# A change to a kernel

A Trainium2 kernel in raw Bass. Each change is traced through the code before it is run; then its result is given, and at the end why.

## The inputs

From the reference program:

~~~python
D_MODEL = 1024
BATCH = 1
SEQ = 512
DEPTH = 1
HEAD_DIM = 64
ATTN_HEADS = 8
ATTN_W = ATTN_HEADS * HEAD_DIM
CONV_W = 256
MEM_HEADS = 4
MEM_W = MEM_HEADS * HEAD_DIM
MIX_W = ATTN_W + CONV_W + MEM_W
N_MEM = 256
DILATED_PATTERNS = ((128, 1), (512, 4), (2048, 16))
ROPE_THETA = 500000.0
ROT_DIM = HEAD_DIM // 4
CONV_K = 31
FFN_CONV_K = 3
D_FF = 2816
IN_COLS = 3 * ATTN_W + 2 * CONV_W + MEM_W
SPLITS = (ATTN_W, 2 * ATTN_W, 3 * ATTN_W, 3 * ATTN_W + 2 * CONV_W)
NORM_EPS = 1e-6
NEG_INF = -1e30
DEPTH_2 = 2
FOX_HEADS = 8
NSA_HEADS = 8
NSA_KV_HEADS = 2
NSA_GROUP = NSA_HEADS // NSA_KV_HEADS
CMP_BLOCK = 32
CMP_STRIDE = 16
CMP_HIDDEN = 4 * HEAD_DIM
SEL_BLOCK = 64
SEL_TOPK = 16
WINDOW = 512
Q_BLOCK = 128
ROPE_DIM = HEAD_DIM // 4
D_FF_2 = 4 * D_MODEL
RMS_EPS = 1e-6
FORGET_BIAS_INIT = 3.0
FORCE_SCORE = 1e6
NEG_BIG = -1e30
FOX_W = FOX_HEADS * HEAD_DIM
NSA_W = NSA_HEADS * HEAD_DIM
KV_W = NSA_KV_HEADS * HEAD_DIM
D_IN = sum(SPLITS_2)
def setup_inputs(seed=0):
    out = dict(first_inputs(seed))
    for name, value in second_inputs(seed + 1).items():
        if name != "x":
            out[name + "_2"] = value
    return out
def setup_inputs(seed=0):
    import zlib
    import numpy as np
    out = dict(_drawn_inputs(seed))
    spreads = {}
    factors = {'mix_norm_g': 6.98,
     'mem_norm_g': 8.0,
     'q_norm_g': 8.0,
     'k_norm_g': 8.0,
     'mq_norm_g': 8.0,
     'mk_norm_g': 8.0,
     'conv_dw_b': 4.167,
     'conv_ln_g': 6.126,
     'conv_ln_b': 7.287,
     'ffn_norm_g': 3.717,
     'ffn_dw_b': 3.722,
     'norm_mix_2': 7.44,
     'b_forget_2': 5.378,
     'cmp_pos_2': 8.0,
     'cmp_b1_2': 8.0,
     'cmp_b2_2': 8.0,
     'norm_mlp_2': 3.831,
     'norm_final_2': 2.867}
    for name, (base, spread) in spreads.items():
        noise = np.random.default_rng([zlib.crc32(name.encode()), seed]).standard_normal(out[name].shape)
        drawn = base * np.exp(spread * noise) if base else spread * noise
        out[name] = __import__('jax').numpy.asarray(drawn.astype(out[name].dtype))
    for name, factor in factors.items():
        out[name] = (out[name] * factor).astype(out[name].dtype)
    return out
~~~

## The kernel

This version passes the check below. Parts that the changes do not touch are left out, as marked.

~~~python
import numpy as np
import concourse.bass as bass
from concourse import mybir
from contextlib import ExitStack
P = 128
S = 512
D = 1024
DC = D // P
HD = 64
NMEM = 256
CONV_K, CONV_W = 31, 256
HALO = CONV_K // 2
FF1, FF2 = 2816, 4096
LAYERS = 2
CMP_LEN, CMP_STEP = 32, 16
NCMP = (S - CMP_LEN) // CMP_STEP + 1
EPS = 1e-6
BIG = 1e30
TT = S // P
RING = 3
# ... lines 21 to 45 left out
def build(nc, xT, memT, positions, wstream, params, fconst, bconst, lncount, trig2, out):
# ... lines 47 to 50 left out
    with ctx:
# ... lines 52 to 55 left out
        def sem(name):
            return ctx.enter_context(nc.semaphore(name))
        w_raw = at("w_raw", [RING, 1024], f32, 0)
        w_hi = at("w_hi", [RING, 1024], f32r, 12 * KIB)
        w_lo = at("w_lo", [RING, 1024], f32r, 24 * KIB)
# ... lines 61 to 64 left out
        T = R + 88 * KIB
# ... lines 66 to 129 left out
        hid_hi = at("hid_hi", [16, S], f32r, R)
        hid_lo = at("hid_lo", [16, S], f32r, R + 32 * KIB)
        sq = at("sq", [2, S], f32, T)
        rt = at("rt", [S], f32, T + 4 * KIB)
        ri = at("ri", [S], f32, T + 6 * KIB)
        tmp = at("tmp", [3, S], f32, T + 8 * KIB)
        t1 = at("t1", [S], f32, T + 14 * KIB)
        acc = t1
# ... lines 138 to 142 left out
        yout = at("yout", [DC, S], f32, 52 * KIB)
        Q = T + 16 * KIB
# ... lines 145 to 148 left out
        bc = at("bc", [5 * P + 4 * 248 + 8 * P], bf16, Q)
# ... lines 150 to 157 left out
        ident, rot, headmean, mean1024, mean256 = (fc[:, i * P:(i + 1) * P] for i in range(5))
# ... lines 159 to 161 left out
        identb, causal = bc[:, 0:P], bc[:, P:5 * P]
        cmask = bc[:, 5 * P:5 * P + 4 * 248].rearrange("p (t n) -> p t n", t=4)
        headsel = bc[:, 5 * P + 4 * 248:].rearrange("p (h n) -> p h n", h=8)
        def pcol(name, i=0, n=1):
            a = PAR[name][0] + i
            return par[:, a:a + n]
        ps = [ctx.enter_context(nc.psum_tensor(f"bank{i}", [P, S], f32)) for i in range(8)]
        w_loaded = [sem(f"w_loaded{i}") for i in range(RING)]
        wake_set, zero_set, w_rounded, w_split, blocks_done = sem("wake_set"), sem("zero_set"), sem("w_rounded"), sem("w_split"), sem("blocks_done")
        x_loaded = [sem(f"x_loaded{n}") for n in range(4)]
        mem_loaded, par_loaded, mask_loaded, pos_loaded, lnc_loaded = (
            sem(n) for n in ("mem_loaded", "par_loaded", "mask_loaded", "pos_loaded", "lnc_loaded"))
        norm_sq, norm_sum, norm_rt, norm_hi, norm_lo = (
            sem(n) for n in ("norm_sq", "norm_sum", "norm_rt", "norm_hi", "norm_lo"))
        par_early, fc_loaded, norm_cols = sem("par_early"), sem("fc_loaded"), sem("norm_cols")
        norm_acc, norm_ri, norm_row = sem("norm_acc"), sem("norm_ri"), sem("norm_row")
        csc_kept, trig_scaled = sem("csc_kept"), sem("trig_scaled")
        rope_split, rot_rounded = sem("rope_split"), sem("rot_rounded")
        rs_kept, rs_applied, rope_in, gated = sem("rs_kept"), sem("rs_applied"), sem("rope_in"), sem("gated")
        act_took, dve_took, dve_chain, act_chain = (
            sem(n) for n in ("act_took", "dve_took", "dve_chain", "act_chain"))
        qk_sq, qk_sum, qk_var, qk_rt, qk_ri, qk_wide, qk_row, qk_raw, qk_final, rope_sum = (
            sem(n) for n in ("qk_sq", "qk_sum", "qk_var", "qk_rt", "qk_ri", "qk_wide", "qk_row", "qk_raw", "qk_final",
                             "rope_sum"))
        rotated, roped, v_turned, v_kept = sem("rotated"), sem("roped"), sem("v_turned"), sem("v_kept")
        trig_angle, trig_filled, trig_packed, trig_ready = (
            sem(n) for n in ("trig_angle", "trig_filled", "trig_packed", "trig_ready"))
        norm_gx, w1_took, w1_kept, w1_folded = sem("norm_gx"), sem("w1_took"), sem("w1_kept"), sem("w1_folded")
        scored, row_min, row_exp, row_sum, p_scaled, p_turned, p_kept, pv_done = (
            sem(n) for n in ("scored", "row_min", "row_exp", "row_sum", "p_scaled", "p_turned", "p_kept",
                             "pv_done"))
        conv_taps, ln_sum, ln_centred, ln_sq, ln_rt, ln_full, ln_hi, ln_lo = (
            sem(n) for n in ("conv_taps", "ln_sum", "ln_centred", "ln_sq", "ln_rt", "ln_full", "ln_hi", "ln_lo"))
        ln_ri, ln_row = sem("ln_ri"), sem("ln_row")
        o_hi, o_lo = sem("o_hi"), sem("o_lo")
        ff_lin, ff_silu, ff_full, ff_sq, ff_hi, ff_lo = (
            sem(n) for n in ("ff_lin", "ff_silu", "ff_full", "ff_sq", "ff_hi", "ff_lo"))
        mix_full, mix_rounded, mix_split = sem("mix_full"), sem("mix_rounded"), sem("mix_split")
        fg_turned, fg_abs, fg_exp, fg_log, fg_cum, fg_parts = (
            sem(n) for n in ("fg_turned", "fg_abs", "fg_exp", "fg_log", "fg_cum", "fg_parts"))
        cmp_full, cmp_out, cmp_biased, cmp_rot, cmp_kept = (
# ... lines 203 to 208 stand in the diff
                 "gg": "act", "add": "dve", "fg": "dve", "fu": "dve", "cp": "dve", "kz": "act",
                 "gate": "act", "qr": "dve", "kr": "dve", "cmp": "act", "w1": "w1", "sig": "dve",
                 "fox": "dve", "nsa": "dve", "relu": "dve"}
        def tile(kind, i, block, n, bank=None):
            who = TAKER[kind]
            taken[who] += 1
            tiles.append((kind, i, block, n, len(tiles) % 4 if bank is None else bank, who, taken[who]))
            return len(tiles) - 1
        IN1 = []
        for n, (kind, i) in enumerate(IN1_ORDER):
            IN1.append(tile(kind, i, B_IN1 + n, 1, n if n < 4 else (n - 4) % 3))
        QK = {t: e for e, t in enumerate(t for t in IN1 if tiles[t][0] in ("q", "k", "qm", "km"))}
        ROPE = {t: n for n, t in enumerate(t for t in IN1 if tiles[t][0] in ("q", "k"))}
        TURNED = {t: n for n, t in enumerate(t for t in IN1 if tiles[t][0] in ("v", "vm"))}
        def tokens(t):
            return NMEM if tiles[t][0] in ("km", "vm") else S
        OUT1 = [tile("add", m, B_OUT1 + m, 1) for m in range(DC)]
        UP1 = [tile(("fg", "fu")[i % 2], i // 2, B_UP1 + i, 1) for i in range(44)]
        DN1 = [tile("add", m, B_DOWN1 + DOWN1_BLOCKS * m, DOWN1_BLOCKS) for m in range(DC)]
# ... lines 228 to 231 left out
        LIN = []
        for l in range(LAYERS):
            o = B_L + l * LAYER_BLOCKS
            ph = {"in": [tile(k, i, o + IN2 + n, 1) for n, (k, i) in enumerate(HEAD2)]}
            for n, four in enumerate(TURN2):
                c = o + TURNS + 6 * n
                ph["in"].append(tile("w1", n, c, 4, 7))
                ph["in"] += [tile(k, i, c + (1, 2, 4, 5)[m], 1) for m, (k, i) in enumerate(four)]
            ph["cmp"] = [t for t in ph["in"] if tiles[t][0] == "w1"]
            ph["gates"] = [tile("sig", n, o + GATES + n, 1, 3) for n in range(16)]
            ph["mix"] = [[tile(k, m, o + BOTH + m, 1, 2 * (m % 3) + n) for n, k in enumerate(("fox", "nsa"))]
                         for m in range(DC)]
            ph["out"] = [tile("add", m, o + OUT2 + m, 1) for m in range(DC)]
            for half in range(2):
                u = o + UPDOWN + 32 * half
                ph[f"up{half}"] = [tile("relu", i, u + i, 1) for i in range(16)]
                ph[f"down{half}"] = [tile("add", m, u + 16 + 2 * m, 2) for m in range(DC)]
            LIN.append(ph)
        def idx_of_rope(t):
            return tiles[t][1] + (4 if tiles[t][0] == "kr" else 0)
        def filled(t):
            return tiles[t][2] + tiles[t][3]
        def took(t):
# ... lines 255 to 260 stand in the diff
            return (DC - 2) * n + max(n - 2, 0)
        NORM_AFTER = {2: OUT1, 3: DN1, 4: LIN[0]["out"], 5: LIN[0]["down1"], 6: LIN[1]["out"], 7: LIN[1]["down1"]}
        SCALED = {}
        for t in IN1[0:4] + UP1 + [t for ph in LIN for t in ph["in"] if tiles[t][0] in ("gate", "kz", "cmp", "v")]:
            SCALED[t] = len(SCALED) + 1
        NORM_G = {0: "mix_g", 1: "mem_g", 2: "ffn_g", 3: "norm_mix0", 4: "norm_mlp0", 5: "norm_mix1",
                  6: "norm_mlp1", 7: "norm_final"}
        U1 = ([("b1", 2 * p + r, t) for p in range(4) for t in range(TT) for r in range(2)]
              + [("mem", 2 * p + r, t) for p in range(2) for t in range(TT) for r in range(2)])
# ... lines 270 to 279 left out
        def width(u):
            kind, _, t = units[u][:3]
# ... lines 282 to 300 left out
        def group_output(u):
            _, h, t = units[u][:3]
# ... lines 303 to 314 left out
        def _(sp):
            sp.dma_start(w_raw[:, 0, :], wstream[0]).then_inc(w_loaded[0], 16)
            for n in range(4):
                sp.dma_start(x[:, 2 * n:2 * n + 2, :], xT[:, 2 * n:2 * n + 2, :]).then_inc(x_loaded[n], 16)
            for s in range(1, RING):
                sp.dma_start(w_raw[:, s, :], wstream[s]).then_inc(w_loaded[s], 16)
            sp.dma_start(mem_x[:, :, :], memT).then_inc(mem_loaded, 16)
            def load(slot, b, unsplit_before=False):
                if unsplit_before:
                    sp.wait_ge(blocks_done, b + (1 - RING))
                else:
                    sp.wait_ge(w_split, b + (1 - RING))
                sp.dma_start(w_raw[:, slot, :], wstream[b]).then_inc(w_loaded[slot], 16)
            for b in range(RING, SINES_AT):
                load(b % RING, b)
            sp.wait_ge(trig_packed, 1)
            sp.wait_ge(trig_filled, 2)
            for n, full in enumerate((sin1, cos1)):
                for row in (0, 8, 64, 72):
                    sp.dma_start(full[row:row + 8, :].rearrange("f (a j) -> f a j", a=16),
                                 trig[:, n, :]).then_inc(trig_ready, 16)
            for n, (b0, b1) in enumerate(RUNS):
                b0 = max(b0, SINES_AT)
                if n:
                    load(b0 % RING, b0, unsplit_before=True)
                    b0 += 1
                with sp.Fori(0, (b1 - b0) // RING) as turn:
                    for j in range(RING):
                        load((b0 + j) % RING, turn * RING + (b0 + j))
                for b in range(b0 + (b1 - b0) // RING * RING, b1):
                    load(b % RING, b)
                if b1 < NBLOCKS:
# ... lines 347 to 352 stand in the diff
                pool.wait_ge(w_loaded[slot], loads * 16)
                if not first:
                    pool.wait_ge(blocks_done, b + (1 - RING))
                nc.gpsimd.tensor_tensor(w_hi[:, slot, :], w_raw[:, slot, :], zeros,
                                        ALU.add).then_inc(w_rounded, 1)
                pool.wait_ge(w_rounded, b + 1)
                nc.gpsimd.tensor_tensor(w_lo[:, slot, :], w_raw[:, slot, :], w_hi[:, slot, :].bitcast(f32),
                                        ALU.subtract).then_inc(w_split, 1)
            nc.gpsimd.memset(zero[:, :], 0.0).then_inc(zero_set, 1)
            nc.gpsimd.memset(cos1[:, :], 1.0).then_inc(trig_filled, 1)
            nc.gpsimd.memset(sin1[:, :], 0.0).then_inc(trig_filled, 1)
            zeros = bass.AP(zero[:, :].tensor, zero[:, :].offset, [zero[:, :].ap[0], [0, 1024]])
            pool.wait_ge(zero_set, 1)
            for s in range(RING):
                split(s, 1, s, first=True)
            def split_run(b0, b1):
                with pool.Fori(0, (b1 - b0) // RING) as turn:
# ... lines 370 to 373 left out
            for n, (b0, b1) in enumerate(RUNS):
                split_run(b0, b1)
                if b1 < NBLOCKS:
                    with pool.Fori(0, 4) as turn:
                        for j in range(6):
                            slot, loads = (b1 + j) % RING, turn * 2 + ((b1 + j) // RING + 1)
                            if j in (0, 3):
                                pool.wait_ge(w_loaded[slot], loads * 16)
                                pool.wait_ge(w_split, turn * 6 + (b1 + j))
                                pool.sem_inc(w_rounded, 1)
                                pool.sem_inc(w_split, 1)
# ... lines 385 to 387 left out
        def _(pe):
            last_on_bank = {}
            def linear(t, hi, lo, cols_, chunks, ready=None, first_chunk=0, last=True, base=0, part=None):
                kind, i, block_, n, bank, _, _ = tiles[t]
                c0, c1 = part or (0, chunks)
                if c0 == 0:
                    if bank in last_on_bank:
                        pe.wait_ge(*took(last_on_bank[bank]))
                    last_on_bank[bank] = t
                for c in range(c0, c1):
                    b_, j = block_ + (c + base) // 8, (c + base) % 8
                    if j == 0 or c == 0:
                        pe.wait_ge(w_split, b_ + 1)
                    if ready is not None:
                        pe.wait_ge(ready[0], ready[1] + c + 1)
                    wh, wl = w_hi[:, b_ % RING, j * P:(j + 1) * P], w_lo[:, b_ % RING, j * P:(j + 1) * P]
                    a_h, a_l = hi[:, first_chunk + c, 0:cols_], lo[:, first_chunk + c, 0:cols_]
                    nc.tensor.matmul(ps[bank][:, 0:cols_], wh, a_h, start=c == 0, stop=False)
                    nc.tensor.matmul(ps[bank][:, 0:cols_], wh, a_l, start=False, stop=False)
# ... lines 407 to 412 stand in the diff
                pe.wait_ge(w_split, b_ + 1)
                for c in range(4 * q, 4 * q + 4):
                    rows, j = slice(64 * (c % 2), 64 * (c % 2) + 64), c % 4
                    mm = nc.tensor.matmul(ps[bank][rows, kv * 256:(kv + 1) * 256], cmp_g[:, kv, c, :],
                                          w_raw[:, b_ % RING, j * 256:(j + 1) * 256], start=c < 2, stop=c >= 14)
                mm.then_inc(blocks_done, 1)
            def fold_w1(l, kv):
                pe.wait_ge(w1_kept, 2 * l + kv + 1)
                for f in range(2):
                    a_ = P + (2 * kv + f) * 2 * NCMP
                    mm = nc.tensor.matmul(ps[4][:, a_:a_ + 2 * NCMP], w1sum[:, f * P:(f + 1) * P], fold,
                                          start=True, stop=True)
                mm.then_inc(w1_folded, 1)
            def norm_rows(n):
                pe.wait_ge(norm_acc, adds_before(n + 1))
                if n == 2:
                    pe.wait_ge(qk_final, len(QK))
                else:
                    pe.wait_ge(norm_rt, n)
                nc.tensor.matmul(ps[7][:, :], mean1024, acc[:, :], start=True, stop=True).then_inc(norm_sum, 1)
            def norm_mean_half(n, part, cols_=S):
                last = (DC - 1) % 2
                if part == 0:
                    pe.wait_ge(norm_acc, adds_before(n) + DC - 2)
                    if n == 1:
                        pe.wait_ge(rs_kept, 1)
                    elif n:
                        pe.wait_ge(norm_rt, n)
                else:
                    pe.wait_ge(norm_sq, DC * (n + 1))
                src = (sq if n != 1 else sqm)[:, last, :] if part else (acc if n != 1 else accm)[:, :]
                for t in range(cols_ // P):
                    mm = nc.tensor.matmul(ps[7][:, t:t + 1], src[:, t * P:(t + 1) * P], mean1024[:, 0:1],
                                          start=part == t == 0, stop=part == 1 and t == cols_ // P - 1)
                return mm
# ... lines 448 to 456 stand in the diff
                    col = ri[:, t:t + 1]
                    mm = nc.tensor.matmul(ps[7][:, t * P:(t + 1) * P], bass.AP(col.tensor, col.offset, [col.ap[0], [0, P]]),
                                          ident, start=True, stop=True)
                mm.then_inc(norm_row, 1)
            def linear_pair(ta, tb, ready, n=None):
                for c in range(DC):
                    linear(ta, hn_hi, hn_lo, S, DC, ready, part=(c, c + 1))
                    linear(tb, hn_hi, hn_lo, S, DC, part=(c, c + 1))
                    if n is not None and c == 3:
                        norm_rows(n)
            def turn_tile(src, bank, n, rows=P):
                for t in range(n):
                    mm = nc.tensor.transpose(ps[bank][:, t * rows:(t + 1) * rows], src[0:rows, t * P:(t + 1) * P],
                                             ident[0:rows, 0:rows])
                return mm
            def rotate(n, src, cols_=S):
# ... lines 473 to 476 left out
                nc.tensor.matmul(ps[5][:, 0:cols_], rot, src, start=True, stop=True).then_inc(rotated, 1)
# ... lines 478 to 481 left out
            def scores(i, u0, freed, n=2):
                kind = units[i][0]
                for u in range(i, i + n):
                    _, h, t = units[u][:3]
# ... lines 486 to 494 left out
                for u in range(i, i + n):
                    _, h, t = units[u][:3]
# ... lines 497 to 507 left out
                    mm = nc.tensor.matmul(s_bank(u)[:, 0:w], q_, k_, start=kind != "fox", stop=True)
                    mm.then_inc(scored, 1)
            def turn(j, u0):
                for u in (j, j + 1):
# ... lines 512 to 514 left out
                    for c in range(width(u) // P):
                        mm = nc.tensor.transpose(ps[4 + u % 2][:, c * P:(c + 1) * P],
                                                 prow[:, u % 4, c * P:(c + 1) * P], ident)
                    mm.then_inc(p_turned, 1)
            def values(j):
                kind, _, t = units[j][:3]
# ... lines 521 to 524 left out
                for c in range(n):
                    for u in (j, j + 1):
# ... lines 527 to 532 left out
                        mm = nc.tensor.matmul(ps[6][rows, 0:P], v_, pT[:, u % 4, c * P:(c + 1) * P],
                                              start=c == 0, stop=c == n - 1)
                mm.then_inc(pv_done, 1)
            def group_values(j):
# ... lines 537 to 542 left out
                for c in range(t2 + 1):
                    for r in range(2):
# ... lines 545 to 550 left out
                        else:
                            mm = nc.tensor.matmul(ps[6][rows, P:2 * P], v_, held[:, 2 + r, c * P:(c + 1) * P],
                                                  start=False, stop=kind == "fox" and c == t2)
                if kind == "win":
                    for r in range(2):
                        mm = nc.tensor.matmul(ps[6][HD * r:HD * r + HD, 0:2 * P], vbd[:, r, (h % 4) * HD:(h % 4 + 1) * HD],
# ... lines 557 to 615 left out
            def conv_mean():
                pe.wait_ge(conv_taps, 2 * CONV_K)
                for c in range(2):
                    mm = nc.tensor.matmul(ps[3][:, :], mean256, conv_acc[:, c, :], start=c == 0, stop=c == 1)
# ... lines 620 to 657 left out
            for i in range(len(IN1) + 2):
# ... lines 659 to 686 left out
                if 0 <= i - 1 < len(IN1):
                    t = IN1[i - 1]
                    w = tokens(t)
                    if t in QK:
# ... lines 691 to 693 left out
                        for c in range(w // P):
                            mm = nc.tensor.matmul(ps[4][:, 2 * c:2 * c + 2], sq[:, QK[t] % 2, c * P:(c + 1) * P],
# ... lines 696 to 731 left out
            for l in range(LAYERS):
# ... lines 733 to 751 left out
                for i in range(len(jobs) + 2):
# ... lines 753 to 788 left out
                    if i == 7:
                        pe.wait_ge(fg_log, l + 1)
                        for t in range(TT):
                            mm = nc.tensor.matmul(ps[4][0:8, t * P:S], lf[:, t, :], tri[:, 0:S - t * P],
                                                  start=t == 0, stop=t == TT - 1)
                        mm.then_inc(fg_cum, 1)
                    if i == 15:
                        pe.wait_ge(*took(ph["cmp"][1]))
                        for g in range(2):
                            for f in range(2):
                                mm = nc.tensor.matmul(ps[4][:, g * NCMP:(g + 1) * NCMP], pcol(f"w2_k{l}", f * P, P),
# ... lines 800 to 806 left out
                    if i == 25:
                        pe.wait_ge(*took(ph["cmp"][3]))
                        pe.wait_ge(v_kept, v_done)
                        for g in range(2):
                            for f in range(2):
                                mm = nc.tensor.matmul(ps[6][0:NCMP, g * HD:(g + 1) * HD],
                                                      hidc[:, 1, f, g * NCMP:(g + 1) * NCMP],
                                                      pcol(f"w2_v{l}", f * HD, HD), start=f == 0, stop=f == 1)
                        mm.then_inc(cmp_out, 1)
# ... lines 816 to 818 left out
                for m in range(DC):
                    fox_, nsa_ = ph["mix"][m]
                    if m >= 2:
                        linear(fox_, ya_hi, ya_lo, S, 4, last=False)
                    if m == 0:
                        pe.wait_ge(o_lo, outputs_before(u1))
                    linear(nsa_, yn_hi, yn_lo, S, 4, base=4)
                first, second = ph["out"][0:2]
                linear(first, mx_hi, mx_lo, S, DC, (mix_split, DC * l), part=(0, 6))
                linear(second, mx_hi, mx_lo, S, DC, part=(0, 2))
                linear(first, mx_hi, mx_lo, S, DC, (mix_split, DC * l), part=(6, DC))
                linear(second, mx_hi, mx_lo, S, DC, part=(2, DC))
                for t in ph["out"][2:]:
                    linear(t, mx_hi, mx_lo, S, DC)
                for half in range(2):
                    up = ph[f"up{half}"]
                    if half == 0:
                        linear_pair(up[0], up[1], (norm_lo, DC * (4 + 2 * l)), 4 + 2 * l)
                    for t in up[2 * (1 - half):]:
# ... lines 838 to 852 stand in the diff
            act.dma_start(par[:, 0:EARLY], params[:, 0:EARLY]).then_inc(par_early, 16)
            act.dma_start(fc[:, :], fconst).then_inc(fc_loaded, 16)
            def norm_first(n, src, hi):
                for c in range(DC):
                    if n == 0 and c % 2 == 0:
                        act.wait_ge(x_loaded[c // 2], 16)
                    if n == 0 and c == 0:
                        act.wait_ge(par_early, 16)
                    A(hi[:, c, :], src[:, c, :], ACT.Identity, scale=pcol(NORM_G[n], c)).then_inc(norm_hi, 1)
                    if n == 0 and c % 2 == 1:
                        if c > 1:
                            act.wait_ge(norm_lo, c - 1)
                        A(ps[5][:, :], src[:, c, :], ACT.Identity, scale=pcol(NORM_G[n], c)).then_inc(norm_gx, 1)
            def norm_first_squares(n, src):
                for c in range(DC):
                    if n == 0 and c >= 3:
                        act.wait_ge(norm_acc, c - 2)
                    elif n and c >= 2:
                        act.wait_ge(norm_acc, (DC - 2) * n + max(c - 2, 1))
                    A(first_sq(c) if n == 0 else mem_sq(c), src[:, c, :], ACT.Square).then_inc(norm_sq, 1)
            def norm_first_root(n, cols_=S):
                act.wait_ge(norm_sum, n + 1)
                A(rt[:, 0:cols_ // P], ps[7][:, 0:cols_ // P], ACT.Sqrt, bias=pcol("eps")).then_inc(norm_rt, 1)
            def norm(n, src):
                for c in range(DC):
                    act.wait_ge(dve_took, tiles[NORM_AFTER[n][c]][6])
                    if c >= 2:
                        act.wait_ge(norm_acc, adds_before(n) + max(c - 2, 1))
                    else:
                        act.wait_ge(norm_sum, n)
# ... lines 883 to 888 stand in the diff
                    A(hn_hi[:, c, :], x[:, c, :], ACT.Identity, scale=pcol(NORM_G[n], c)).then_inc(norm_hi, 1)
                    if c >= 2:
                        act.wait_ge(norm_acc, adds_before(n) + max(c - 2, 1))
                    else:
                        act.wait_ge(norm_sum, n)
                    A(sq[:, c % 2, :], x[:, c, :], ACT.Square).then_inc(norm_sq, 1)
                act.wait_ge(norm_sum, n + 1)
                A(rt[:, :], ps[7][:, :], ACT.Sqrt, bias=pcol("eps")).then_inc(norm_rt, 1)
            def exp_row(u):
                kind, w = units[u][0], width(u)
                act.wait_ge(row_min, u + 1)
                src = srow[:, u % 4, :] if kind == "b1" else s_bank(u)[:, 0:w]
                k = col_of(u)
                ins = A(exponentials(u), src, ACT.Exp, scale=-1.0, bias=cols[:, 0, k:k + 1], accum_out=cols[:, 1, k:k + 1])
                if kind not in GATED:
                    ins.then_inc(row_exp, 1)
                else:
                    ins.then_inc(row_sum, 1)
                    act.wait_ge(row_sum, sum(1 for v in units[:u + 1] if v[0] in GATED))
                    _, h, t = units[u][:3]
# ... lines 909 to 973 left out
            for i in range(len(IN1) + 1):
# ... lines 975 to 990 left out
                if i < len(IN1):
                    t = IN1[i]
                    kind, idx, _, _, bank = tiles[t][:5]
# ... lines 994 to 1022 left out
                if 1 <= i:
# ... lines 1024 to 1026 left out
                    if t in QK:
                        e, n8 = QK[t], 2 * w // P
                        q_like = kind in ("q", "qm")
                        half = slice(8 * (e % 2), 8 * (e % 2) + n8)
# ... lines 1031 to 1037 left out
                        col = cols[:, 1, half]
# ... lines 1039 to 1058 left out
            for j in range(22 + 1):
                for k in range(2):
                    if j < 22:
# ... lines 1062 to 1066 left out
                        A(yrow[:, (2 * j + k) % 4, :], ps[tiles[t][4]][:, :], ACT.Identity, scale=pcol("ffn_w", 3 * ch + 1),
                          bias=pcol("ffn_b", ch)).then_inc(ff_lin, 1)
# ... lines 1069 to 1076 left out
            for l in range(LAYERS):
# ... lines 1078 to 1081 left out
                for i in range(len(jobs) + 1):
                    if i < len(jobs):
                        t = jobs[i]
                        kind, idx, _, _, bank = tiles[t][:5]
# ... lines 1086 to 1089 left out
                        src = ps[bank]
# ... lines 1091 to 1118 left out
                    if i >= 2 and tiles[jobs[i - 2]][0] == "w1" and tiles[jobs[i - 2]][1] % 2:
# ... lines 1120 to 1124 left out
                        for f in range(2):
                            a_ = P + (2 * kv + f) * 2 * NCMP
                            A(hidc[:, kv, f, :], ps[4][:, a_:a_ + 2 * NCMP], ACT.Gelu_apprx_tanh,
                              bias=pcol(f"b1_{'kv'[kv]}{l}", f)).then_inc(w1_took, 1)
# ... lines 1129 to 1137 left out
                norm_ahead(4 + 2 * l, ph["out"])
                for half in range(2):
                    for i, t in enumerate(ph[f"up{half}"]):
                        n = 22 + 32 * l + 16 * half + i
                        act.wait_ge(*took(t))
                        act.wait_ge(ff_lo, n - 1)
                        if half and i == 0:
                            act.wait_ge(blocks_done, filled(ph["down0"][-1]))
# ... lines 1146 to 1156 stand in the diff
            chain = [0]
            def link(ins):
                chain[0] += 1
                ins.then_inc(dve_chain, 1)
                dve.wait_ge(dve_chain, chain[0])
            def norm_add(n, c, cols_=S):
                dve.wait_ge(norm_sq, DC * n + c + 1)
                if c > 1:
                    dve.wait_ge(norm_acc, adds_before(n) + c - 1)
                run, q_ = (accm, sqm) if n == 1 else (acc, sq)
                V.tensor_tensor(run[:, 0:cols_], q_[:, 0, 0:cols_] if c == 1 else run[:, 0:cols_],
                                first_sq(c) if n == 0 else mem_sq(c) if n == 1 else q_[:, c % 2, 0:cols_],
                                ALU.add).then_inc(norm_acc, 1)
            def norm_inverse(n, cols_=S):
                dve.wait_ge(norm_rt, n + 1)
                V.reciprocal(ri[:, 0:cols_ // P], rt[:, 0:cols_ // P]).then_inc(norm_ri, 1)
            def norm_factor(n):
                dve.wait_ge(norm_rt, n + 1)
                V.reciprocal(rs[:, :], rt[:, :]).then_inc(rs_kept, 1)
            def scale(t):
# ... lines 1177 to 1188 stand in the diff
                    V.scalar_tensor_tensor(out=lo[:, c, :], in0=src[:, c, :], scalar=pcol(NORM_G[n], c),
                                           in1=hi[:, c, :].bitcast(f32), op0=ALU.mult, op1=ALU.subtract).then_inc(norm_lo, 1)
            def norm_columns(n, cols_=S):
                a, b = (0, TT) if n == 0 else (TT, TT + cols_ // P)
                dve.wait_ge(norm_rt, n + 1)
                V.tensor_scalar(cols[:, 3, a:b], ps[7][:, 0:b - a], EPS, EPS, ALU.add, ALU.mult)
                V.reciprocal(cols[:, 2, a:b], rt[:, 0:b - a]).then_inc(norm_cols, 1)
            taps = [0]
            def conv_tap():
# ... lines 1198 to 1202 left out
                src, w = conv_in[:, c, k:k + S], pcol("conv_w", c * CONV_K + k)
                run = ps[3][:, :]
                if k == 0:
                    dve.wait_ge(*took(IN1[2 * c]))
# ... lines 1207 to 1263 left out
            def write_output(j, hi, lo, n):
                dve.wait_ge(pv_done, outputs_before(j) + 1)
                src = ps[6][:, 0:n]
                if len(hi.shape) == 3:
                    src = src.rearrange("p (h n) -> p h n", n=P)
# ... lines 1269 to 1281 left out
            def attend(u0, un, gate_tiles):
# ... lines 1283 to 1296 left out
                for g in range(1, 17):
# ... lines 1298 to 1302 left out
                    dve.wait_ge(blocks_done, filled(gate_tiles[g - 1]))
                    V.tensor_tensor(sg[:, g - 1, :], ps[3][:, :], rs[:, :], ALU.mult).then_inc(dve_took, 1)
                    if g < 16:
                        minima(j + 4)
                        minima(j + 6)
                    if g == 1 or units[j - 4][0] == "win":
                        write_output(j - 4, *group_output(j - 4), 2 * P)
                    if g < 16:
                        scale_rows(j + 4)
# ... lines 1312 to 1318 stand in the diff
                        norm_add(n, m - 1)
                    if n is not None and n < 7:
                        dve.wait_ge(norm_hi, DC * n + m + 1)
# ... lines 1322 to 1328 stand in the diff
            for c in range(DC):
                gx = ps[4 + c % 2][:, :]
                if c % 2 == 0:
                    dve.wait_ge(x_loaded[c // 2], 16)
                if c >= 2:
                    dve.wait_ge(norm_lo, c - 1)
                if c % 2 == 0:
                    link(V.tensor_scalar(gx, x[:, c, :], pcol("mix_g", c), None, ALU.mult))
                    dve.wait_ge(norm_hi, c + 1)
# ... lines 1338 to 1369 left out
            for i in range(len(IN1) + 2):
# ... lines 1371 to 1396 left out
                if 0 <= i - 1 < len(IN1) and IN1[i - 1] in QK:
                    t = IN1[i - 1]
                    kind, idx, _, _, bank = tiles[t][:5]
                    if t in ROPE:
                        n = ROPE[t]
                        part = (t1, ri)[n % 2]
# ... lines 1403 to 1410 left out
                    half = slice(8 * (e % 2), 8 * (e % 2) + n8)
# ... lines 1412 to 1427 left out
                if 0 <= i - 2 < len(IN1) and IN1[i - 2] in QK:
# ... lines 1429 to 1432 left out
                    if t in ROPE:
                        n = ROPE[t]
                        part = (t1, ri)[n % 2]
# ... lines 1436 to 1456 left out
            for j in range(22 + 1):
                for k in range(2):
# ... lines 1459 to 1471 left out
                    if j < 22:
                        t = UP1[2 * j + k]
                        ch, y, src = j + 22 * k, yrow[:, (2 * j + k) % 4, :], ps[tiles[t][4]]
# ... lines 1475 to 1481 left out
            for l in range(LAYERS):
# ... lines 1483 to 1495 left out
                for i in range(len(jobs) + 2):
                    if 0 <= i - 2 < len(jobs) and tiles[jobs[i - 2]][0] in ("qr", "kr"):
                        t = jobs[i - 2]
                        kind, idx, _, _, bank = tiles[t][:5]
# ... lines 1500 to 1512 left out
                    if i < len(jobs) and tiles[jobs[i]][0] in ("qr", "kr"):
                        kind, idx, _, _, bank = tiles[jobs[i]][:5]
# ... lines 1515 to 1540 left out
                    if i < len(jobs) and tiles[jobs[i]][0] == "cmp":
                        kv = tiles[jobs[i]][1]
                        dve.wait_ge(*took(jobs[i]))
                        for g in range(2):
                            src = cmp_t[:, g, 0:1]
                            src = bass.AP(src.tensor, src.offset, [src.ap[0], [2, 16], [CMP_STEP, NCMP]])
# ... lines 1547 to 1587 left out
                    if i == 19:
                        dve.wait_ge(cmp_rot, l + 1)
                        for g in range(2):
                            cs_ = [csc[:, n, 0:NCMP] for n in range(2)]
# ... lines 1592 to 1600 left out
                for m in range(DC):
# ... lines 1602 to 1605 left out
                    V.scalar_tensor_tensor(out=mt[:, 0, :], in0=sg[:, 2 * m, :], scalar=1.0, in1=ps[tiles[fox_][4]][:, :],
                                           op0=ALU.add, op1=ALU.mult).then_inc(dve_took, 1)
                    V.scalar_tensor_tensor(out=mt[:, 1, :], in0=sg[:, 2 * m + 1, :], scalar=1.0, in1=ps[tiles[nsa_][4]][:, :],
                                           op0=ALU.add, op1=ALU.mult).then_inc(dve_took, 1)
                    dve.wait_ge(*took(nsa_))
                    V.tensor_tensor(tmp[:, m % 3, :], mt[:, 0, :], mt[:, 1, :], ALU.add).then_inc(mix_full, 1)
# ... lines 1612 to 1618 left out
                for half in range(2):
                    up = ph[f"up{half}"]
                    for i in range(len(up) + 1):
                        n = 22 + 32 * l + 16 * half + i
                        if i < len(up):
                            dve.wait_ge(blocks_done, filled(up[i]))
                            if n >= 25:
                                dve.wait_ge(ff_sq, n - 24)
                            V.scalar_tensor_tensor(out=tmp[:, n % 3, :], in0=ps[tiles[up[i]][4]][:, :], scalar=0.0,
                                                   in1=rs[:, :], op0=ALU.max, op1=ALU.mult).then_inc(dve_took, 1)
                        if i:
                            dve.wait_ge(ff_hi, n)
# ... lines 1631 to 1637 stand in the diff
    w = w.reshape(kc_, P, mt_, P).transpose(2, 1, 0, 3)
    pad = -kc_ % 8
    if pad:
        w = np.concatenate([w, np.zeros((mt_, P, pad, P), w.dtype)], axis=2)
    return w.reshape(mt_, P, (kc_ + pad) // 8, 1024).transpose(0, 2, 1, 3).reshape(-1, P, 1024)
def _stream(i):
    w, kvm = i["w_in"][0], i["w_mem_kv"][0]
    glu = w[:, 1536:2048].reshape(D, 2, 2, P).transpose(0, 2, 1, 3).reshape(D, 512)
    at = {"ga": (glu, 0, 256), "gg": (glu, 128, 256), "q": (w, 0, P), "k": (w, 512, P), "v": (w, 1024, P),
# ... lines 1647 to 1673 left out
        for half in range(2):
# ... lines 1675 to 1733 left out
    both = ((p[:, None] % 64 == n[None, :]) & (n[None, :] < 2 * NCMP)).astype(f)
# ... lines 1735 to 1742 left out
        for part in (0, 32, 64):
# ... lines 1744 to 1774 left out
~~~

## The check

Each version is built for the chip and then run in the instruction-level simulator with its race detector on. The run must end, and the outputs must be finite and agree with the reference within bounds. A version can fail by a data race, a semaphore race, a deadlock, NaN or inf, wrong values, a read of memory that it has not written, or a refusal by the build. The simulator fills memory that was never written with NaN and refuses most reads of bytes that still belong to an earlier tile.

## Change 1, to the kernel above

~~~diff
--- before.py
+++ after.py
@@ -203,6 +203,8 @@
             sem(n) for n in ("cmp_full", "cmp_out", "cmp_biased", "cmp_rot", "cmp_kept"))
         c_scored, c_shift, c_exp, c_prob, c_turned, c_kept = (
             sem(n) for n in ("c_scored", "c_shift", "c_exp", "c_prob", "c_turned", "c_kept"))
+        end_full, end_added, end_sq, end_sum, end_rt, end_ri, end_row = (
+            sem(n) for n in ("end_full", "end_added", "end_sq", "end_sum", "end_rt", "end_ri", "end_row"))
         trig2_loaded, out_full, out_stored = sem("trig2_loaded"), sem("out_full"), sem("out_stored")
         tiles, taken = [], {"act": 0, "dve": 0, "w1": 0}
         TAKER = {"q": "dve", "k": "dve", "qm": "act", "km": "act", "v": "act", "vm": "act", "ga": "dve",
@@ -255,6 +257,10 @@
             return {"act": act_took, "dve": dve_took, "w1": w1_took}[tiles[t][5]], tiles[t][6]
         def first_sq(c):
             return sq[:, 0, :] if c == 0 else sq[:, 1, :] if c == DC - 1 else ps[6 + c % 2][:, :]
+        def end_half(half):
+            return slice(half * (S // 2), (half + 1) * (S // 2))
+        def end_bank(half):
+            return ps[(7, 4)[half]]
         def mem_sq(c):
             return sqm[:, c % 2, :] if c in (0, DC - 1) else ps[(6, 4)[c % 2]][:, 0:NMEM]
         def adds_before(n):
@@ -347,6 +353,11 @@
                     with sp.Fori(0, 4) as turn:
                         for j in range(6):
                             load((b1 + j) % RING, turn * 6 + (b1 + j), unsplit_before=j in (0, 3))
+            for half in range(2):
+                for c in range(0, DC, half + 1):
+                    sp.wait_ge(out_full, DC * half + c + 1)
+                    sp.dma_start(out[:, c, end_half(half)], yout[:, c, end_half(half)]).then_inc(out_stored, 16)
+            sp.wait_ge(out_stored, 16 * 2 * DC)
         @block.gpsimd
         def _(pool):
             def split(slot, loads, b, first=False):
@@ -407,6 +418,41 @@
                     mm = nc.tensor.matmul(ps[bank][:, 0:cols_], wl, a_h, start=False, stop=c == chunks - 1)
                     if last and (j == 7 or c == chunks - 1):
                         mm.then_inc(blocks_done, 1)
+            def linear_end(t, hi, lo, half, c0, c1):
+                _, _, block_, _, bank, _, _ = tiles[t]
+                if half == c0 == 0:
+                    pe.wait_ge(*took(last_on_bank[bank]))
+                cs_ = end_half(half)
+                for c in range(c0, c1):
+                    b_, j = block_ + c // 8, c % 8
+                    if half == 0 and j == 0:
+                        pe.wait_ge(w_split, b_ + 1)
+                    wh, wl = w_hi[:, b_ % RING, j * P:(j + 1) * P], w_lo[:, b_ % RING, j * P:(j + 1) * P]
+                    nc.tensor.matmul(ps[bank][:, cs_], wh, hi[:, c, cs_], start=c == 0, stop=False)
+                    nc.tensor.matmul(ps[bank][:, cs_], wh, lo[:, c, cs_], start=False, stop=False)
+                    mm = nc.tensor.matmul(ps[bank][:, cs_], wl, hi[:, c, cs_], start=False, stop=c == 15)
+                if c1 == 16:
+                    mm.then_inc(end_full, 1)
+            def end_sums():
+                pe.wait_ge(norm_acc, adds_before(7) + DC - 2)
+                pe.wait_ge(norm_rt, 7)
+                for t in range(TT):
+                    nc.tensor.matmul(end_bank(t // 2)[:, t:t + 1], acc[:, t * P:(t + 1) * P], mean1024[:, 0:1],
+                                     start=t % 2 == 0, stop=False)
+            def end_mean(half):
+                pe.wait_ge(end_sq, half + 1)
+                for t in (2 * half, 2 * half + 1):
+                    mm = nc.tensor.matmul(end_bank(half)[:, t:t + 1], sq[:, (DC - 1) % 2, t * P:(t + 1) * P],
+                                          mean1024[:, 0:1], start=False, stop=t % 2 == 1)
+                mm.then_inc(end_sum, 1)
+            def end_spread(half):
+                pe.wait_ge(end_ri, half + 1)
+                for t in (2 * half, 2 * half + 1):
+                    col = ri[:, t:t + 1]
+                    mm = nc.tensor.matmul(ps[5 + half][:, t * P:(t + 1) * P],
+                                          bass.AP(col.tensor, col.offset, [col.ap[0], [0, P]]),
+                                          ident, start=True, stop=True)
+                mm.then_inc(end_row, 1)
             def linear_w1(t, half):
                 _, n, block_, _, bank, _, _ = tiles[t]
                 kv, b_, q = n // 2, block_ + 3 * half, 2 * (n % 2) + half
@@ -448,9 +494,9 @@
             def norm_mean(n, cols_=S):
                 norm_mean_half(n, 0, cols_)
                 norm_mean_half(n, 1, cols_).then_inc(norm_sum, 1)
-            def stay_awake(n):
+            def stay_awake(n, bank=6):
                 for _ in range(n):
-                    nc.tensor.matmul(ps[6][:, :], identb, bc[:, 5 * P:9 * P], start=True, stop=True)
+                    nc.tensor.matmul(ps[bank][:, :], identb, bc[:, 5 * P:9 * P], start=True, stop=True)
             def norm_spread(n, cols_=S):
                 pe.wait_ge(norm_ri, 2 if n else 1)
                 for t in range(cols_ // P):
@@ -838,15 +884,20 @@
                         linear(t, hn_hi, hn_lo, S, DC)
                     for n, t in enumerate(ph[f"down{half}"]):
                         if t == LIN[-1]["down1"][-1]:
-                            linear(t, hid_hi, hid_lo, S, 16, part=(0, 12))
-                            norm_mean_half(7, 0)
-                            linear(t, hid_hi, hid_lo, S, 16, part=(12, 16))
+                            linear_end(t, hid_hi, hid_lo, 0, 0, 12)
+                            end_sums()
+                            linear_end(t, hid_hi, hid_lo, 0, 12, 16)
+                            linear_end(t, hid_hi, hid_lo, 1, 0, 5)
+                            end_mean(0)
+                            linear_end(t, hid_hi, hid_lo, 1, 5, 9)
+                            end_spread(0)
+                            linear_end(t, hid_hi, hid_lo, 1, 9, 16)
                         else:
                             linear(t, hid_hi, hid_lo, S, 16, (ff_lo, 22 + 32 * l + 16 * half) if n == 0 else None)
-            stay_awake(5)
-            norm_mean_half(7, 1).then_inc(norm_sum, 1)
-            stay_awake(2)
-            norm_spread(7)
+            stay_awake(3, 0)
+            end_mean(1)
+            stay_awake(2, 0)
+            end_spread(1)
         @block.scalar
         def _(act):
             A = nc.scalar.activation
@@ -883,6 +934,22 @@
                     A(sq[:, c % 2, :], src[:, c, :], ACT.Square).then_inc(norm_sq, 1)
                 act.wait_ge(norm_sum, n + 1)
                 A(rt[:, 0:TT], ps[7][:, 0:TT], ACT.Sqrt, bias=pcol("eps")).then_inc(norm_rt, 1)
+            def norm_end():
+                for c in range(DC - 1):
+                    act.wait_ge(dve_took, tiles[NORM_AFTER[7][c]][6])
+                    if c >= 2:
+                        act.wait_ge(norm_acc, adds_before(7) + max(c - 2, 1))
+                    else:
+                        act.wait_ge(norm_sum, 7)
+                    A(sq[:, c % 2, :], x[:, c, :], ACT.Square).then_inc(norm_sq, 1)
+                c = DC - 1
+                act.wait_ge(norm_acc, adds_before(7) + c - 2)
+                for half in range(2):
+                    cs_, ts_ = end_half(half), slice(2 * half, 2 * half + 2)
+                    act.wait_ge(end_added, half + 1)
+                    A(sq[:, c % 2, cs_], x[:, c, cs_], ACT.Square).then_inc(end_sq, 1)
+                    act.wait_ge(end_sum, half + 1)
+                    A(rt[:, ts_], end_bank(half)[:, ts_], ACT.Sqrt, bias=pcol("eps")).then_inc(end_rt, 1)
             def norm_ahead(n, ts_):
                 for c in range(DC):
                     act.wait_ge(dve_took, tiles[ts_[c]][6])
@@ -1146,11 +1213,11 @@
                         A(sq[:, n % 2, :], tmp[:, n % 3, :], ACT.Square).then_inc(ff_sq, 1)
                         act.wait_ge(ff_sq, n - 21)
                         A(hid_hi[:, i, :], sq[:, n % 2, :], ACT.Copy).then_inc(ff_hi, 1)
-            norm(7, x)
-            for c in range(DC):
-                act.wait_ge(out_full, c + 1)
-                act.dma_start(out[:, c, :], yout[:, c, :]).then_inc(out_stored, 16)
-            act.wait_ge(out_stored, 16 * DC)
+            norm_end()
+            for c in range(1, DC, 2):
+                act.wait_ge(out_full, DC + c + 1)
+                act.dma_start(out[:, c, end_half(1)], yout[:, c, end_half(1)]).then_inc(out_stored, 16)
+            act.wait_ge(out_stored, 16 * 2 * DC)
         @block.vector
         def _(dve):
             V = nc.vector
@@ -1177,12 +1244,20 @@
                 dve.wait_ge(blocks_done, filled(t))
                 bank = ps[tiles[t][4]]
                 V.tensor_tensor(bank[:, :], bank[:, :], rs[:, :], ALU.mult).then_inc(rs_applied, 1)
-            def norm(n, src):
-                norm_inverse(n)
-                dve.wait_ge(norm_row, 2)
+            def end_add(t, half):
+                cs_ = end_half(half)
+                dve.wait_ge(end_full, half + 1)
+                V.tensor_tensor(x[:, DC - 1, cs_], ps[tiles[t][4]][:, cs_], x[:, DC - 1, cs_], ALU.add).then_inc(end_added, 1)
+            def end_scale(half):
+                cs_, ts_ = end_half(half), slice(2 * half, 2 * half + 2)
+                dve.wait_ge(end_rt, half + 1)
+                V.reciprocal(ri[:, ts_], rt[:, ts_]).then_inc(end_ri, 1)
+                dve.wait_ge(end_row, half + 1)
                 for c in range(DC):
-                    V.scalar_tensor_tensor(out=yout[:, c, :], in0=src[:, c, :], scalar=pcol(NORM_G[n], c), in1=ps[7][:, :],
-                                           op0=ALU.mult, op1=ALU.mult).then_inc(out_full, 1)
+                    if c == DC - 1:
+                        dve.wait_ge(end_added, half + 1)
+                    V.scalar_tensor_tensor(out=yout[:, c, cs_], in0=x[:, c, cs_], scalar=pcol(NORM_G[7], c),
+                                           in1=ps[5 + half][:, cs_], op0=ALU.mult, op1=ALU.mult).then_inc(out_full, 1)
             def norm_low(n, src, hi, lo, chunks):
                 for c in chunks:
                     dve.wait_ge(norm_hi, DC * n + c + 1)
@@ -1312,7 +1387,7 @@
                         scale_rows(j + 6)
                 write_output(j, *group_output(j), 2 * P)
             def add_residual(ts_, n=None):
-                for m, t in enumerate(ts_):
+                for m, t in enumerate(ts_[:-1] if n == 7 else ts_):
                     dve.wait_ge(blocks_done, filled(t))
                     V.tensor_tensor(x[:, m, :], ps[tiles[t][4]][:, :], x[:, m, :], ALU.add).then_inc(dve_took, 1)
                     if n is not None and 2 <= m < DC - 1:
@@ -1322,7 +1397,7 @@
                         V.scalar_tensor_tensor(out=hn_lo[:, m, :], in0=x[:, m, :], scalar=pcol(NORM_G[n], m),
                                                in1=hn_hi[:, m, :].bitcast(f32), op0=ALU.mult,
                                                op1=ALU.subtract).then_inc(norm_lo, 1)
-                    if n is not None and m >= DC - 2 and (n < 7 or m < DC - 1):
+                    if n is not None and m >= DC - 2:
                         norm_add(n, m)
             V.memset(wake[:, :], 0.0).then_inc(wake_set, 1)
             dve.wait_ge(par_early, 16)
@@ -1631,7 +1706,9 @@
                             V.tensor_tensor(hid_lo[:, i - 1, :], sq[:, (n - 1) % 2, :], hid_hi[:, i - 1, :].bitcast(f32),
                                             ALU.subtract).then_inc(ff_lo, 1)
                     add_residual(ph[f"down{half}"], 5 + 2 * l if half else None)
-            norm(7, x)
+            for half in range(2):
+                end_add(LIN[-1]["down1"][-1], half)
+                end_scale(half)
 def _blocks(w, chunks=8):
     k, m = w.shape
     kc_, mt_ = k // P, m // P
~~~

### Trace

1. Hunks in order.
- Seven semaphores `end_full … end_row` are added.
- `end_half` gives columns 0:256 or 256:512. `end_bank` gives bank 7 or bank 4.
- SP gains stores of half 0 (all c) and half 1 (even c).
- PE gains `linear_end` (last down tile, in two column halves of its one bank), `end_sums`/`end_mean` (banks 7 and 4) and `end_spread` (banks 5 and 6).
- `stay_awake` takes a bank, and the tail uses bank 0.
- The PE tail now interleaves the half-1 chunks with the half-0 norm steps.
- ACT gains `norm_end` (sq, rt) and stores half 1 for odd c.
- DVE loses `norm(7, x)` and gains `end_add`/`end_scale`. `add_residual` skips the last tile when n == 7, and the `norm_add` condition is simplified.

2. Do the counts on `norm_acc` and `norm_sq` still close? For n = 7, DVE runs m = 0..6. For m = 2..6, `norm_add(n, m - 1)` adds c = 1..5, and m = 6 also runs `norm_add(7, 6)`. That makes 6 adds. `end_sums` waits for `adds_before(7) + DC - 2`, which is 6 more than the base. `norm_add(7, 6)` needs `norm_sq` at 56 + 7 = 63, and `norm_end` issues squares c = 0..6, reaching 63. The counts agree.

3. Is sq reused too early? Square c = 2 into sq[0] waits for one add of this norm, and c = 4 waits for two. The half squares of c = 7 go to sq[1], last read by the add of c = 5, which is the fifth. The wait `adds_before(7) + c - 2` is exactly 5. Closed.

4. Can the blocks or the ring stall? The last tile covers blocks N-2 and N-1 and no longer raises `blocks_done`. Pool's last split waits for `b + (1 - RING)`, which is N-3, and every earlier block (N-2 of them) has counted. `add_residual` no longer waits on `filled` of the last tile. Half 1 rereads both blocks in slots nothing reloads. Its missing `w_split` waits are covered by half 0's waits on the same queue. No stall here.

5. Sum banks. For bank 7, t = 0 has `start=t % 2 == 0` and t = 1 starts on clear bits. Bank 4 does the same for t = 2, 3. `end_mean` adds with start=False in disjoint columns, so each group keeps its bits. `pe.wait_ge(norm_rt, 7)` puts the earlier Sqrt reads of bank 7 first. ACT reads bank 7 after `end_sum` 1 and bank 4 after `end_sum` 2, with no later PE write to either. Sound.

6. Wait cycle across engines for half 0: `end_full` 1 → `end_add` → `end_added` 1 → ACT square → `end_sq` 1 → `end_mean(0)` → `end_sum` 1 → Sqrt → `end_rt` 1 → reciprocal → `end_ri` 1 → `end_spread(0)` → `end_row` 1 → scales. PE has half-1 chunks between, none of which waits on anything. Half 1 repeats this after DVE's eight half-0 scales. No cycle.

7. Spread and output. Half 0 scales read bank 5 while half 1's spread writes bank 6, a separate bank. ri columns 0:2 and 2:4 are disjoint. `out_full` reaches 8, then 16. SP waits for c + 1 and 8 + c + 1, ACT for 8 + c + 1. SP has 8 + 4 stores and ACT has 4, so 16 × 16 = 256 meets `16 * 2 * DC`. Each half-row is stored once.

8. Does early writing of yout touch hid? yout starts at 52 KiB, and half 0's scales may run while PE still reads hid in chunks 9..15 of half 1. The value of R is left out, so this overlap cannot be decided.

9. Does `stay_awake(…, 0)` hit the last tile's bank? The last tile's bank is `len(tiles) % 4`, and the IN1/HEAD2 lists are left out, so its number cannot be fixed from the printed lines. If it is not 0, the last reader of bank 0 was an earlier residual add, done before `end_ri` 1, which PE has waited for.

10. The remaining place is the last tile's own bank, call it b. `linear_end(t, …, 0, 12, 16)` ends half 0 with `mm.then_inc(end_full, 1)`. The next PE line is `linear_end(t, hid_hi, hid_lo, 1, 0, 5)`: 15 matmuls into `ps[bank][:, cs_]`, columns 256:512 of the same bank b on all 128 partitions. Is there a wait in front of them? The only bank wait is `if half == c0 == 0: pe.wait_ge(*took(last_on_bank[bank]))`, false for half 1. `w_split` is waited only for half 0. So none.

11. What does DVE do then? `dve.wait_ge(end_full, half + 1)` passes at 1, and `V.tensor_tensor(x[:, DC - 1, cs_], ps[tiles[t][4]][:, cs_], …)` reads columns 0:256 of bank b, partitions 0..127. The first PE wait that depends on that read is `end_sq` 1 in `end_mean(0)`, which follows the 15 matmuls. The DVE read and the PE writes are therefore unordered, and they start from the same event.

12. Do disjoint columns excuse it? A PSUM bank is 2 KiB per partition, so both halves sit in one bank and in all four quadrants. The Trainium skill's PSUM page says any two engines on the same bank and quadrant at once raise a collision even at disjoint columns, with no arbitration, and readers mostly get wrong data. The first half-1 matmul also carries start=True, which clears the written-bits of the whole bank, though not half 0's data. The clash therefore stands. The new code gives banks 7/4 and 5/6 to separate halves, but not this tile.

13. Half 1's own read is clean: `end_full` 2 follows the last matmul into b, provided b is not 0 (step 9).

14. Weighing: counts, sums, stores and the wait chain close. The certain fault is `end_add` for half 0 reading bank b while PE writes its other half with no order between them. It is met on every schedule of the two queues. Possible overlaps in steps 8 and 9 rest on unseen lines; they would come no earlier. The expected first failure is a PSUM bank conflict reported as a data race. The remaining doubt is whether the detector judges by bank or only by the bytes touched.

Verdict before the run: it fails with a data race (chance of passing: 32 in 100).

### Result

The version failed with a data race.

~~~text
PsumBankConflict: PSUM bank conflict (core 0): DVE READ(bank3) and the earlier PE WRITE(bank3) both use PSUM bank 3, partitions 0-31, and nothing orders them: the earlier instruction is PE instruction #9910 and engine DVE is only synchronized with PE instructions through #9895.
Prior Instruction I-12514 :  PE Matmult out=[dt.float32@bank3_set+256:[[512, 128], [1, 256]]] in=[dt.float32r@hid_hi_118_set+2304:[[8192, 128], [1, 256]], dt.float32r@w_lo_51_set+2560:[[3072, 128], [1, 128]]] start_tensor_calc=False stop_tensor_calc=False tile_size=(128, 128) tile_position=(0, 0) 
Current Instruction I-18609 : DVE TensorTensor wait:S[end_full]>=1 out=[dt.float32@x_52_set+3584:[[4096, 128], [1, 256]]] in=[dt.float32@bank3_set:[[512, 128], [1, 256]], dt.float32@x_52_set+3584:[[4096, 128], [1, 256]]] op=AluOpType.add  update:S[end_added]++1
~~~

## Trying a fix

Steps 10 to 12 found this. Bank 3 is the last tile's: PE #9910 writes half 1 there at hid_hi+2304, chunk 4, while DVE I-18609 holds only end_full 1, PE through #9895. Half 1 needs its own bank; waiting for end_added would lose the overlap.

~~~diff
--- before.py
+++ after.py
@@ -262,4 +262,6 @@
         def end_bank(half):
             return ps[(7, 4)[half]]
+        def end_tile_bank(t, half):
+            return (tiles[t][4] - half) % 4
         def mem_sq(c):
             return sqm[:, c % 2, :] if c in (0, DC - 1) else ps[(6, 4)[c % 2]][:, 0:NMEM]
@@ -420,6 +422,6 @@
                         mm.then_inc(blocks_done, 1)
             def linear_end(t, hi, lo, half, c0, c1):
-                _, _, block_, _, bank, _, _ = tiles[t]
-                if half == c0 == 0:
+                block_, bank = tiles[t][2], end_tile_bank(t, half)
+                if c0 == 0:
                     pe.wait_ge(*took(last_on_bank[bank]))
                 cs_ = end_half(half)
@@ -1248,5 +1250,6 @@
                 cs_ = end_half(half)
                 dve.wait_ge(end_full, half + 1)
-                V.tensor_tensor(x[:, DC - 1, cs_], ps[tiles[t][4]][:, cs_], x[:, DC - 1, cs_], ALU.add).then_inc(end_added, 1)
+                V.tensor_tensor(x[:, DC - 1, cs_], ps[end_tile_bank(t, half)][:, cs_], x[:, DC - 1, cs_],
+                                ALU.add).then_inc(end_added, 1)
             def end_scale(half):
                 cs_, ts_ = end_half(half), slice(2 * half, 2 * half + 2)
~~~

Half 0 stays in bank 3 and half 1 goes to bank 2, whose previous tile is the seventh down tile; the wait on its add now precedes the first half-1 matmul. Sums use banks 7 and 4, spreads 5 and 6, and stay_awake 0, so none meets either half. No count changes. The chief risk is the early write of yout over hid: if R is likely 52 KiB, only hid_hi chunks 0 to 7 are covered, all read before end_spread(0). Chance of passing: 88 in 100.

The patched version passed the check.

The run confirms that bank 2 for half 1 removes the conflict and that no other fault shows in the simulator; the patched version was not run on a chip. The patch cures the fault and keeps the overlap of the half-1 matmuls with the half-0 norm. The forecast was too strict in saying that half 1 needs its own bank and that a wait for `end_added` would lose the overlap: a wait by PE for `end_added` 1 before half 1 would also order the two accesses, and would give up only the overlap with the half-0 add, since the square, the root and the scales come after that add. Its second wait adds no order, since `end_sums` already waits for sums that depend on that add. The forecast's value of R, 52 KiB, was a guess at left-out lines, and the run does not prove it.

## Why change 1 failed

The deciding rule is in the message and on the Trainium skill's PSUM page: two engines conflict per bank and 32-partition quadrant, even at disjoint columns. The page measured such pairs raising `PSUM_COLLISION`, with readers mostly getting wrong data, so on a chip the read could come back wrong too. Before the change, `add_residual` waited on `blocks_done` for `filled(t)`, which the tile's last matmul raised, so PE had finished the whole bank.

The trace in hindsight. The forecast of the trace was right. Steps 10 to 12 hold and decided it.

Steps 8 and 9 rested on left-out lines. The result settles that the tile's bank is 3, so step 9's tail on bank 0 did not meet it. It also settles step 14's doubt: the detector judges by bank, since the write covers columns 256:512 and the read 0:256. Step 8's overlap of `yout` with `hid` stays undecided by the printed lines; the patched version keeps the same early scales, and the simulator reported nothing there.

To carry over. When a matmul tile is split into column halves so that another engine can drain one while PE fills the other, check that the halves use different PSUM banks, or that PE waits for the drain; disjoint columns of one bank on the same partitions can still collide when nothing orders the two engines.
